# A change to a kernel

A Trainium2 kernel in Tile for eight cores. Each change is traced through the code before it is run; then its result is given, and at the end why.

## The inputs

From the reference program:

~~~python
D_MODEL = 2048
BATCH = 1
SEQ = 512
DEPTH = 1
HEAD_DIM = 64
N_HEADS_TOTAL = D_MODEL // HEAD_DIM
N_HEADS_A = N_HEADS_TOTAL // 4
N_KV_A = N_HEADS_A // 4
N_HEADS_B = N_HEADS_TOTAL // 4
N_HEADS_C = N_HEADS_TOTAL // 2
BLOCK = 128
WINDOW_A = 128
DILATED_PAIRS = ((128, 1), (512, 4), (2048, 16))
N_BUCKETS = 32
T5_MAX_DIST = 2048
D_FF = 256 * (-(-(8 * D_MODEL // 3) // 256))
CONV_WIDTH = 3
EPS = 1e-6
NEG_INF = -1e30
A_Q = N_HEADS_A * HEAD_DIM
A_KV = N_KV_A * HEAD_DIM
B_W = N_HEADS_B * HEAD_DIM
C_W = N_HEADS_C * HEAD_DIM
IN_WIDTH = A_Q + 2 * A_KV + 3 * B_W + 3 * C_W
MIX_WIDTH = A_Q + B_W + C_W
kernel_name = "hymba_style_swa_stickbreak_dilated_convffn"
_drawn_inputs = setup_float32
def setup_float32(seed: int = 0) -> dict:
    key = jax.random.key(0)
    ks = jax.random.split(key, 20)
    f32 = jnp.float32
    def nrm(k, shape, scale):
        return jax.random.normal(k, shape, f32) * scale
    return {
        "x": nrm(ks[0], (BATCH, SEQ, D_MODEL), 1.0),
        "attn_norm": 1.0 + nrm(ks[1], (DEPTH, D_MODEL), 0.02),
        "w_in": nrm(ks[2], (DEPTH, D_MODEL, IN_WIDTH), D_MODEL ** -0.5),
        "a_q_gain": 1.0 + nrm(ks[3], (DEPTH, HEAD_DIM), 0.02),
        "a_k_gain": 1.0 + nrm(ks[4], (DEPTH, HEAD_DIM), 0.02),
        "a_sinks": nrm(ks[5], (DEPTH, N_HEADS_A), 0.5),
        "c_q_gain": 1.0 + nrm(ks[6], (DEPTH, HEAD_DIM), 0.02),
        "c_k_gain": 1.0 + nrm(ks[7], (DEPTH, HEAD_DIM), 0.02),
        "rel_bias_table": nrm(ks[8], (N_BUCKETS, N_HEADS_A + N_HEADS_C), 0.5),
        "mix_out_gain": 1.0 + nrm(ks[9], (DEPTH, MIX_WIDTH), 0.02),
        "w_out": nrm(ks[10], (DEPTH, MIX_WIDTH, D_MODEL), MIX_WIDTH ** -0.5),
        "ffn_norm": 1.0 + nrm(ks[11], (DEPTH, D_MODEL), 0.02),
        "w_up": nrm(ks[12], (DEPTH, D_MODEL, 2 * D_FF), D_MODEL ** -0.5),
        "conv_w": nrm(ks[13], (DEPTH, CONV_WIDTH, 2 * D_FF), CONV_WIDTH ** -0.5),
        "conv_b": nrm(ks[14], (DEPTH, 2 * D_FF), 0.02),
        "w_down": nrm(ks[15], (DEPTH, D_FF, D_MODEL), D_FF ** -0.5),
    }
def setup_float32(seed=0):
    import zlib
    import numpy as np
    out = dict(_drawn_inputs(seed))
    spreads = {}
    factors = {'a_q_gain': 6.564,
     'a_k_gain': 8.0,
     'a_sinks': 57.318,
     'c_q_gain': 5.033,
     'c_k_gain': 5.436,
     'mix_out_gain': 3.636,
     'ffn_norm': 5.068,
     'conv_b': 5.098}
    for name, (base, spread) in spreads.items():
        noise = np.random.default_rng([zlib.crc32(name.encode()), seed]).standard_normal(out[name].shape)
        drawn = base * np.exp(spread * noise) if base else spread * noise
        out[name] = __import__('jax').numpy.asarray(drawn.astype(out[name].dtype))
    for name, factor in factors.items():
        out[name] = (out[name] * factor).astype(out[name].dtype)
    return out
def setup_inputs():
    return {k: jnp.asarray(v).astype(jnp.bfloat16) for k, v in setup_float32(0).items()}
~~~

## The kernel

This version passes the check below. Parts that the changes do not touch are left out, as marked.

~~~python
import math
import numpy as np
import ml_dtypes
import concourse.bass as bass
import concourse.tile as tile
from concourse import mybir
F32, BF, HF = mybir.dt.float32, mybir.dt.bfloat16, mybir.dt.float16
ACT = mybir.ActivationFunctionType
OP = mybir.AluOpType
GROUP = [list(range(8))]
EIGHT = ("core_a", "core_b", "hbm")
EPS = 1e-6
def input_shard_spec():
    return {
        "w_out": (None, None, EIGHT),
        "w_down": (None, None, EIGHT),
        "a_sinks": (None, EIGHT),
        "ffn_norm": (None, EIGHT),
    }
def _bucket(d):
    d = np.maximum(d, 0)
    large = 16 + (np.log(np.maximum(d, 1).astype(np.float32) / np.float32(16)) / np.float32(math.log(128.0))
                  * np.float32(16)).astype(np.int32)
    return np.where(d < 16, d, np.minimum(large, 31))
# ... lines 25 to 48 left out
def kernel(tc, ins, outs):
# ... lines 50 to 57 left out
    with ExitStack() as top, ExitStack() as whole:
        pool = lambda **kw: top.enter_context(tc.tile_pool(**kw))
        cons = pool(name="cons", bufs=1)
        psum = top.enter_context(tc.psum_pool(name="psum", bufs=1))
        work = pool(name="work", bufs=3)
        def bank(tag, bufs):
            def get(shape, dt=F32):
                return psum.tile(shape, dt, name="p" + tag, tag=tag, bufs=bufs)
            return get
        pa, pb, pc = bank("a", 2), bank("b", 3), bank("c", 3)
        E = mybir.EngineType
        manual = lambda: tc.manual_schedule(engines={E.PE, E.Activation, E.DVE, E.Pool})
        def behind(ins, first, cls=mybir.DependencyClass.Sync):
            tc.add_manual_dep(ins.ins, first.ins.name, mybir.DependencyInfo(cls, mybir.DependencyReason.DATA),
                              reason="order")
        long = pool(name="long", bufs=1)
        attp = tc.tile_pool(name="att", bufs=1, side="right")
        att = attp.__enter__()
        p1 = tc.tile_pool(name="p1", bufs=1)
# ... lines 77 to 79 left out
        def load(**kw):
            paced.append(nc.sync.dma_start(**kw))
            if len(paced) > 3:
                behind(paced[-1], paced[-4])
            return paced[-1]
        z0 = long.tile([128, 12288], BF, name="z0", tag="z")
        xn = [z0[:, t * 2048:(t + 1) * 2048] for t in range(4)]
        an = cons.tile([16, 128], BF, name="an")
        c16 = cons.tile([128, 768], HF, name="c16")
        cbf = cons.tile([128, 384], BF, name="cbf")
        oh = cons.tile([32, 640], BF, name="oh")
        lm = cons.tile([3, 640], F32, name="lm")
# ... lines 92 to 98 left out
        def load_in(name, *segs, step=16):
            w = p1c.tile([128, 16, sum(n for _, n in segs)], BF, name=name)
            dst = 0
            for src, n in segs:
                for k in range(0, 16, step):
                    load(out=w[:, k:k + step, dst:dst + n], in_=wv[:, k:k + step, bass.ds(src, n)])
                dst += n
            return w
        const(oh[:], ohn, "oht")
        const(lm[:], lmn, "lmt")
        w_cq = load_in("w_cq", (2304 + pid * 128, 128), step=8)
        const(cbf[:, 128:384], cbn[:, 128:384].copy(), "cbu")
        const(c16[:], c16n, "c16t")
        w_ck = load_in("w_ck", (3328 + pid * 128, 128), step=8)
        w_abq = load_in("w_abq", (pid * 64, 64), (768 + pid * 64, 64))
        w_abk = load_in("w_abk", (512 + kv * 64, 64), (1280 + pid * 64, 64))
        w_v = load_in("w_v", (4352 + pid * 128, 128), (640 + kv * 64, 64), (1792 + pid * 64, 64))
        wo = att.tile([128, 16, 256], BF, name="wo")
# ... lines 117 to 120 left out
        xres = att.tile([128, 4, 256], BF, name="xres")
        load(out=xres[:], in_=x[:, bass.ds(pid * 256, 256)].rearrange("(t p) c -> p t c", p=128))
        wuv = w_up.rearrange("(k p) c -> p k c", p=128)
        def load_up(w, dst, src, n, step=4):
            return [load(out=w[:, k:k + step, dst:dst + n], in_=wuv[:, k:k + step, bass.ds(src + pid * 704, n)])
                    for k in range(0, 16, step)]
        wu1 = long.tile([128, 16, 640], BF, name="wu1")
        load_up(wu1, 0, 0, 384)
        load_up(wu1, 384, 5632, 256)
        wu2 = long.tile([128, 16, 768], BF, name="wu2", tag="z")
        load_up(wu2, 0, 384, 320)
        ident, tri, ones, strict, big, flip = (c16[:, i * 128:(i + 1) * 128] for i in range(6))
        tab = cons.tile([32, 3], BF, name="tab")
        sm = cons.tile([36, 128], BF, name="sm")
        sink = cons.tile([128, 1], BF, name="sink")
        sinkf = cons.tile([128, 1], F32, name="sinkf")
        cv = cons.tile([8, 768], BF, name="cv")
        c32 = cons.tile([128, 256], F32, name="c32")
        identb, blk, ind = cbf[:, 0:128], cbf[:, 128:256], cbf[:, 256:384]
        ident32, ones32 = c32[:, 0:128], c32[:, 128:256]
        epsc = cons.tile([128, 1], F32, name="epsc")
        mhalf = cons.tile([128, 12], F32, name="mhalf")
        gan = cons.tile([128, 16], BF, name="gan")
        strip = att.tile([128, 3, 512], F32, name="strip")
        vec = cons.tile([3, 640], F32, name="vec")
        vecd = dram.tile([3, 640], F32, name="vecd")
        col = cons.tile([128, 36], F32, name="col")
        qg = cons.tile([128, 2], F32, name="qg")
        colv = cons.tile([128, 6, 8], F32, name="colv")
        mixv = cons.tile([128, 4], F32, name="mixv")
        xT = p1c.tile([128, 16, 512], BF, name="xT")
        kC = att.tile([128, 512], HF, name="kC")
        qC = [att.tile([128, 512], HF, name=f"qC{h}") for h in range(2)]
        kAB = att.tile([128, 512], HF, name="kAB")
        qA = att.tile([128, 512], HF, name="qA")
        qB = att.tile([128, 512], HF, name="qB")
        nqB = att.tile([128, 512], HF, name="nqB")
        v = att.tile([128, 4, 2, 256], HF, name="v")
        gCt = [att.tile([128, 8, 130], F32, name=f"gC{h}") for h in range(2)]
        gC = [g[:].bitcast(BF) for g in gCt]
        gABt = [att.tile([128, 8, 132], F32, name=f"gAB{h}") for h in range(2)]
        gAB = [g[:].bitcast(BF) for g in gABt]
        payCt = [att.tile([128, 130], F32, name=f"payC{h}") for h in range(2)]
        payABt = [att.tile([128, 132], F32, name=f"payAB{h}") for h in range(2)]
        sq2 = [att.tile([128, 256], BF, name=f"sq2{h}") for h in range(4)]
        payXt = [long.tile([128, 129], F32, name=f"payX{t}") for t in range(4)]
        gXt = [long.tile([128, 2, 8, 129], F32, name=f"gX{h}") for h in range(2)]
        gX = [g[:].bitcast(BF) for g in gXt]
        x1 = long.tile([128, 4, 256], F32, name="x1")
        spare = gXt[1][:].rearrange("p a b c -> p (a b c)")
        junk = spare[:, 0:1024].bitcast(BF)
        sp = [[att.tile([128, 256], HF, name=f"sp{h}{j}") for j in range(4)] for h in range(2)]
        aB = [[att.tile([128, 256], HF, name=f"aB{h}{j}") for j in range(4)] for h in range(2)]
        with manual():
# ... lines 175 to 199 left out
            def keep_warm(n, a):
                for i in range(n):
                    nc.tensor.matmul(warm[:], lhsT=a[:, 0:128], rhs=a[:, 0:512], start=True, stop=True)
            keep_warm(8, zero)
            ssq = cons.tile([128, 4, 3], F32, name="ssq")
            def square(t, act, i, a, b):
                if act:
                    nc.scalar.activation(junk[:, a:b], xn[t][:, a:b], ACT.Square, accum_out=ssq[:, t, i:i + 1])
                else:
                    nc.vector.tensor_tensor_reduce(junk[:, a:b], xn[t][:, a:b], xn[t][:, a:b], 1.0, 0.0,
                                                   OP.mult, OP.add, ssq[:, t, i:i + 1])
            def turn_x(t, k0, act):
                ps = (pc if act else pa)([128, 8, 128], BF)
                for k in range(8):
                    nc.tensor.transpose(ps[:, k, :], xn[t][:, (k0 + k) * 128:(k0 + k + 1) * 128], identb)
                dst = xT[:, k0:k0 + 8, t * 128:(t + 1) * 128]
                if act:
                    nc.scalar.activation(dst, ps[:], ACT.Copy)
                else:
                    nc.vector.tensor_copy(dst, ps[:])
            def gain(e, w, k0, k1, a=0, b=128):
                e.tensor_tensor(w[:, k0:k1, a:b].bitcast(HF), w[:, k0:k1, a:b],
                                gan[:, k0:k1].unsqueeze(2).broadcast_to([128, k1 - k0, b - a]), OP.mult)
            for t in range(4):
                turn_x(t, 0, False)
                turn_x(t, 8, True)
                if t == 0:
                    ps = pb([128, 16], BF)
                    nc.tensor.transpose(ps[:], an[:], identb[0:16, 0:16])
                    nc.vector.tensor_copy(gan[:], ps[:])
                keep_warm(2 if t < 3 else 7, xn[0])
                if t < 3:
                    square(t, True, 0, 0, 512)
                    square(t, False, 1, 512, 768)
            one2 = cons.tile([2, 128], BF, name="one2")
            nc.vector.memset(one2[:], 1.0)
            for t in range(3):
                square(t, True, 2, 768, 2048)
            square(3, True, 0, 768, 2048)
            nc.vector.memset(ssq[:, 3, 1:2], 0.0)
            gain(nc.vector, w_cq, 0, 8)
            gain(nc.vector, w_cq, 8, 16)
            for a, b in ((0, 512), (512, 640)):
                ps = pb([3, b - a])
                nc.tensor.matmul(ps[:], lhsT=tab[:], rhs=oh[:, a:b], start=True, stop=True)
                nc.vector.tensor_tensor(vec[:, a:b], ps[:], lm[:, a:b], OP.add)
            nc.gpsimd.tensor_copy(sm[32:36, 64:128], sm[32:36, 0:64])
            nc.gpsimd.dma_start(out=vecd[:], in_=vec[:])
            square(3, False, 2, 0, 768)
            gain(nc.vector, w_ck, 0, 8)
            gain(nc.vector, w_ck, 8, 16)
            val = cons.tile([128, 4, 2], F32, name="val")
            vhl = cons.tile([128, 4, 2, 2], BF, name="vhl")
            rows2 = spare[0:2, 1536:2048].bitcast(BF).rearrange("p (a b) -> p a b", a=2)
            rbc = spare[:, 1024:1536]
            def row_norms():
                m = work.tile([128, 4], F32, name="m", tag="w0", bufs=12)
                nc.vector.tensor_reduce(m[:], ssq[:], mybir.AxisListType.X, OP.add)
                nc.vector.tensor_scalar(m[:], m[:], 1.0 / 2048, EPS, OP.mult, OP.add)
                nc.vector.tensor_scalar(val[:, :, 0], m[:], EPS, None, OP.mult)
                ln = work.tile([128, 4], F32, name="ln", tag="w0", bufs=12)
                nc.scalar.activation(ln[:], m[:], ACT.Ln)
                nc.scalar.activation(val[:, :, 1], ln[:], ACT.Exp, scale=-0.5)
                nc.vector.tensor_copy(vhl[:, :, :, 0], val[:])
                nc.vector.tensor_tensor(vhl[:, :, :, 1], val[:], vhl[:, :, :, 0], OP.subtract)
            def row_turn():
                for i in range(2):
                    ps = pb([2, 512])
                    for t in range(4):
                        nc.tensor.matmul(ps[:, t * 128:(t + 1) * 128], lhsT=vhl[:, t, i, :], rhs=identb, start=True, stop=True)
                    nc.scalar.activation(rows2[:, i, :], ps[:], ACT.Copy)
            def row_spread():
                ps = pb([128, 512])
                nc.tensor.matmul(ps[:], lhsT=one2[:], rhs=rows2[:, 1, :], start=True, stop=True)
                nc.scalar.activation(rbc, ps[:], ACT.Copy)
            base = vecd[:]
            skew = bass.AP(tensor=base.tensor, offset=base.offset, ap=[[1, 128], [640, 3], [1, 512]])
            nc.gpsimd.dma_start(out=strip[:], in_=skew)
            nc.gpsimd.tensor_copy(c32[:, 0:128], ident)
            nc.gpsimd.tensor_copy(c32[:, 128:256], ones)
            nc.gpsimd.tensor_copy(sinkf[:], sink[:])
            class Proj:
                def __init__(self, w, bank=pa):
                    self.w, self.k = w, 0
                    self.ps = bank([128, 512])
                def run(self, n):
                    for k in range(self.k, self.k + n):
                        nc.tensor.matmul(self.ps[:], lhsT=self.w[:, k, :].bitcast(HF), rhs=xT[:, k, :], start=(k == 0), stop=(k == 15))
                    self.k += n
            def norm_sq(ps, rows):
                sq = work.tile([128, 512], BF, name="sq", tag="w1", bufs=8)
                nc.scalar.activation(sq[0:rows], ps[0:rows], ACT.Square)
                return sq
            def norm_out(dst, ps, sq, gain, rows, rev):
                ms = pc([128, 512])
                nc.tensor.matmul(ms[0:rows], lhsT=blk[0:rows, 0:rows], rhs=sq[0:rows], start=True, stop=False)
                nc.tensor.matmul(ms[0:rows], lhsT=one2[:, 0:rows], rhs=rows2[:, 0, :], start=False, stop=True)
                rs = work.tile([128, 512], F32, name="rs", tag="w2", bufs=5)
                nc.scalar.activation(rs[0:rows], ms[0:rows], ACT.Ln)
                nc.scalar.activation(rs[0:rows], rs[0:rows], ACT.Exp, scale=-0.5)
                for d, a, b in dst:
                    f = (lambda t: t.rearrange("p (i q) -> p i q", i=4)) if rev else (lambda t: t)
                    o = f(d)[:, :, ::-1] if rev else d
                    nc.vector.scalar_tensor_tensor(o, f(ps[a:b]), gain[a:b], f(rs[a:b]), OP.mult, OP.mult)
            class Soft:
                def __init__(self, q, k, strip_h, i, lo, sinks):
                    self.n = n = (i + 1 - lo) * 128
                    self.lo, self.i, self.sinks = lo, i, sinks
                    self.strip_h = strip_h
                    s = self.s = pb([128, n])
                    nc.tensor.matmul(s[:], lhsT=q[:, i * 128:(i + 1) * 128], rhs=k[:, lo * 128:(i + 1) * 128],
                                     start=True, stop=True)
                def exps(self):
                    n, s, sinks, strip_h = self.n, self.s, self.sinks, self.strip_h
                    neg = work.tile([128, 512], F32, name="neg", tag="w2", bufs=5)
                    st = self.st = work.tile([128, 4], F32, name="st", tag="w0", bufs=12)
                    nc.vector.tensor_tensor_reduce(neg[:, 0:n], s[:], strip_h[:, 512 - n:512], 1.0, -3e38, OP.add, OP.max, st[:, 0:1])
                    if sinks:
                        nc.vector.tensor_scalar(st[:, 1:2], st[:, 0:1], sinkf[:], -1.0, OP.max, OP.mult)
                    else:
                        nc.vector.tensor_scalar(st[:, 1:2], st[:, 0:1], -1.0, None, OP.mult)
                    p = self.p = work.tile([128, 512], HF, name="p", tag="w3", bufs=4)
                    nc.scalar.activation(p[:, 0:n], neg[:, 0:n], ACT.Exp, bias=st[:, 1:2], accum_out=st[:, 2:3])
                    if sinks:
                        nc.scalar.activation(st[:, 3:4], sinkf[:], ACT.Exp, bias=st[:, 1:2])
                def scale(self):
                    st = self.st
                    if self.sinks:
                        nc.vector.tensor_tensor(st[:, 2:3], st[:, 2:3], st[:, 3:4], OP.add)
                    ri = work.tile([128, 1], F32, name="ri", tag="w0", bufs=12)
                    nc.vector.reciprocal(ri[:], st[:, 2:3])
                    fr = self.fr = work.tile([128, 128], HF, name="fr", tag="w1", bufs=8)
                    nc.vector.tensor_scalar(fr[:], flip, ri[:], None, OP.mult)
                def turn(self):
                    p, n, fr = self.p, self.n, self.fr
                    self.ps = pc([128, n])
                    for j in range(n // 128):
                        nc.tensor.matmul(self.ps[:, j * 128:(j + 1) * 128], lhsT=p[:, j * 128:(j + 1) * 128], rhs=fr[:],
                                         start=True, stop=True)
                def keep(self, act):
                    self.pt = att.tile([128, self.n], HF, name="pt", tag=f"pt{self.n}", bufs=4)
                    if act:
                        nc.scalar.activation(self.pt[:], self.ps[:], ACT.Copy)
                    else:
                        nc.vector.tensor_copy(self.pt[:], self.ps[:])
            class Values:
                def __init__(self, t):
                    self.t = t
                    self.ps = pa([128, 2, 2, 64])
                    for k in range(16):
                        nc.tensor.matmul(self.ps[:].rearrange("p a b c -> p (a b c)"), lhsT=xT[:, k, t * 128:(t + 1) * 128],
                                         rhs=w_v[:, k, :].bitcast(HF), start=(k == 0), stop=(k == 15))
                def keep(self):
                    r = val[:, self.t, 1:2]
                    nc.vector.tensor_scalar(v[:, self.t, :, 0:64], self.ps[:, :, 0, :], r, None, OP.mult)
                    nc.scalar.activation(v[:, self.t, :, 192:256], self.ps[:, :, 1, :], ACT.Copy, scale=r)
            def span(hh, j):
                return max(hh * 256, j * 128), hh * 256 + 256
            def stick_z(hh, j):
                a, b = span(hh, j)
                z = pc([128, b - a])
                nc.tensor.matmul(z[:], lhsT=kAB[:, j * 128:(j + 1) * 128], rhs=qB[:, a:b], start=True, stop=True)
                return z
            def stick_l(hh, j, z):
                a, b = span(hh, j)
                az = work.tile([128, 512], F32, name="az", tag="w2", bufs=5)
                nc.scalar.activation(az[:, 0:b - a], z[:], ACT.Abs)
                nc.scalar.activation(az[:, 0:b - a], az[:, 0:b - a], ACT.Exp, scale=-1.0)
                nc.scalar.activation(az[:, 0:b - a], az[:, 0:b - a], ACT.Ln, bias=1.0)
                return az
            def stick_sp(hh, j, z, az):
                a, b = span(hh, j)
                o = a - hh * 256
                nc.vector.scalar_tensor_tensor(sp[hh][j][:, o:256], z[:], 0.0, az[:, 0:b - a], OP.max, OP.add)
                if j >= 2 * hh:
                    nc.vector.tensor_tensor(sp[hh][j][:, o:o + 128], sp[hh][j][:, o:o + 128], strict, OP.mult)
            def stick_e(hh, j):
                a, b = span(hh, j)
                o = a - hh * 256
                e = pb([128, 256])
                nc.tensor.matmul(e[:, o:256], lhsT=kAB[:, j * 128:(j + 1) * 128], rhs=nqB[:, a:b], start=True, stop=False)
                if j >= 2 * hh:
                    nc.tensor.matmul(e[:, o:o + 128], lhsT=ident, rhs=big, start=False, stop=False)
                for jj in range(j + 1, 2 * hh + 2):
                    oo = span(hh, jj)[0] - hh * 256
                    nc.tensor.matmul(e[:, oo:256], lhsT=ones, rhs=sp[hh][jj][:, oo:256], start=False, stop=False)
                nc.tensor.matmul(e[:, o:256], lhsT=tri, rhs=sp[hh][j][:, o:256], start=False, stop=True)
                nc.scalar.activation(aB[hh][j][:, o:256], e[:, o:256], ACT.Exp, scale=-1.0)
            cq = Proj(w_cq)
            gain(nc.gpsimd, w_abk, 0, 16)
            gain(nc.gpsimd, w_v, 0, 16)
            nc.gpsimd.dma_start(out=cv[0:6, 0:704],
                                in_=ins["conv_w"][0].rearrange("i (h c) -> (i h) c", h=2)[:, bass.ds(pidg * 704, 704)])
            nc.gpsimd.dma_start(out=cv[6:8, 0:704],
                                in_=ins["conv_b"].rearrange("o (h c) -> (o h) c", h=2)[:, bass.ds(pidg * 704, 704)])
            nc.gpsimd.tensor_copy(cv[:, 704:768], cv[:, 640:704])
            cq.run(16)
            row_norms()
            sq_q = norm_sq(cq.ps, 128)
            ck = Proj(w_ck)
            gain(nc.vector, w_abq, 0, 8)
            gain(nc.vector, w_abq, 8, 16)
            ck.run(6)
            row_turn()
            ck.run(6)
            ps = pb([128, 36], BF)
            nc.tensor.transpose(ps[:], sm[:], identb[0:36, 0:36])
            nc.vector.tensor_copy(col[:], ps[:])
            nc.vector.tensor_scalar(qg[:], col[:, 32:36:2], 0.125, None, OP.mult)
            row_spread()
            norm_out([(qC[0][0:64], 0, 64), (qC[1][64:128], 64, 128)], cq.ps, sq_q, qg[:, 0:1], 128, True)
            ck.run(4)
            sq_k = norm_sq(ck.ps, 128)
            abq = Proj(w_abq, pb)
            abq.run(3)
            norm_out([(kC[:], 0, 128)], ck.ps, sq_k, col[:, 33:34], 128, False)
            abq.run(13)
            nc.vector.scalar_tensor_tensor(qB[64:128], abq.ps[64:128], 0.125, rbc[64:128], OP.mult, OP.mult)
            sq_q = norm_sq(abq.ps, 64)
        if True:
            abk = Proj(w_abk)
            gain(nc.vector, w_v, 0, 16, 128, 192)
            gain(nc.vector, w_v, 0, 16, 192, 256)
            start_c = lambda i, h: lambda: Soft(qC[h], kC, strip[:, 1 + h, :], i, 0, False)
            start_a = lambda i: lambda: Soft(qA, kAB, strip[:, 0, :], i, max(0, i - 1), True)
            soft, start = [], [f for hh in range(2) for f in
                               [start_c(i, h) for i in (2 * hh, 2 * hh + 1) for h in range(2)] + [start_a(2 * hh), start_a(2 * hh + 1)]]
            def begin(u):
                if u < 12:
                    soft.append(start[u]())
            zs, ls = {}, {}
            begin(0)
            abk.run(4)
            soft[0].exps()
            norm_out([(qA[0:64], 0, 64)], abq.ps, sq_q, qg[:, 1:2], 64, True)
            begin(1)
            nc.gpsimd.tensor_scalar(nqB[64:128], qB[64:128], -1.0, None, OP.mult)
            abk.run(4)
            soft[1].exps()
            begin(2)
            soft[0].scale()
            sticks = [[(0, 1), (0, 0)], [], [(1, 3)], [(1, 2)], [(1, 1)], [(1, 0)]]
            def step(u, fill, n=None, early=False, mid=None):
                soft[u].turn()
                if u + 2 < 12:
                    soft[u + 2].exps()
                if early:
                    fill()
                begin(u + 3)
                if u + 1 < 12:
                    soft[u + 1].scale()
                if mid:
                    mid()
                if n is not None:
                    stage = lambda m: sticks[m] if 0 <= m < 6 else []
                    for s in stage(n):
                        zs[s] = stick_z(*s)
                    for s in stage(n - 2):
                        stick_sp(*s, zs[s], ls[s])
                    for s in stage(n - 1):
                        ls[s] = stick_l(*s, zs[s])
                    for s in stage(n - 3):
                        stick_e(*s)
                if not early:
                    fill()
                soft[u].keep(u % 3 == 1)
            vals = []
            def value(t):
                vals.append(Values(t))
                if len(vals) > 1:
                    vals[-2].keep()
            step(0, lambda: abk.run(8))
            nc.vector.tensor_tensor(kAB[64:128], abk.ps[64:128], rbc[64:128], OP.mult)
            sq_k = norm_sq(abk.ps, 64)
            value(0)
            norm_out([(kAB[0:64], 0, 64)], abk.ps, sq_k, col[:, 35:36], 64, False)
            step(1, lambda: value(1), early=True)
            step(2, lambda: None, 0)
        def mix_c(hh):
            o = pa([128, 256])
            for i in (0, 1):
                for h in range(2):
                    for j in range(2 * hh + i + 1):
                        nc.tensor.matmul(o[:, i * 128:(i + 1) * 128], lhsT=v[:, j, 0, h * 128:(h + 1) * 128],
                                         rhs=soft[6 * hh + 2 * i + h].pt[:, j * 128:(j + 1) * 128], start=(h == 0 and j == 0),
                                         stop=(h == 1 and j == 2 * hh + i))
            return o
        def mix_ab(hh):
            o = pa([128, 256])
            for i in (0, 1):
                q = 2 * hh + i
                for j in range(q + 1):
                    nc.tensor.matmul(o[:, i * 128:(i + 1) * 128], lhsT=v[:, j, 1, 128:256],
                                     rhs=aB[hh][j][:, i * 128:(i + 1) * 128], start=(j == 0), stop=False)
                lo = max(0, q - 1)
                for j in range(lo, q + 1):
                    nc.tensor.matmul(o[:, i * 128:(i + 1) * 128], lhsT=v[:, j, 1, 0:128],
                                     rhs=soft[6 * hh + 4 + i].pt[:, (j - lo) * 128:(j - lo + 1) * 128], start=False, stop=(j == q))
            return o
        def mixed(o, pay, gain, sq):
            nc.scalar.activation(sq[:], o[:], ACT.Square)
            nc.vector.tensor_scalar(pay[:, 0:128].bitcast(BF), o[:], gain, None, OP.mult)
        def send(cc, n, dst, src, stats, sq, width):
            if stats:
                st = pb([128, 2, width])
                for t in range(2):
                    nc.tensor.matmul(st[:, t, :], lhsT=sq[:, t * 128:(t + 1) * 128],
                                     rhs=ind[:, 0:2] if width == 2 else ind[:, 2:3], start=True, stop=True)
                nc.scalar.activation(src[:, 128:128 + 2 * width], st[:].rearrange("p a b -> p (a b)"), ACT.Copy)
            inc = cc.remote_dma_broadcast_einops(dst[:], src[:], remote_sem=cc.sems[n], repeat="R p f -> S p R f")
            return inc, cc.last_trigger
        last_exp = []
        def token_scale(name, g, n, width, act):
            r = long.tile([128, n], F32, name=name)
            nc.vector.tensor_reduce(r[:], g.rearrange("p r f -> p f r"), mybir.AxisListType.X, OP.add)
            if act:
                nc.vector.tensor_scalar(r[:], r[:], 1.0 / width, None, OP.mult)
                nc.scalar.activation(r[:], r[:], ACT.Ln, bias=epsc[:])
                last_exp.append(nc.scalar.activation(r[:], r[:], ACT.Exp, scale=-0.5))
            else:
                nc.vector.tensor_scalar(r[:], r[:], 1.0 / width, EPS, OP.mult, OP.add)
                nc.gpsimd.tensor_tensor(r[:], r[:], mhalf[:, 0:n], OP.pow)
            return r
        class Out:
            def __init__(self, hh):
                self.hh = hh
                self.pc, self.pab = {}, {}
            def rc(self, act):
                self.rC = token_scale(f"rC{self.hh}", gCt[self.hh][:, :, 128:130], 2, 1024, act)
            def rab(self, act):
                self.rAB = token_scale(f"rAB{self.hh}", gABt[self.hh][:, :, 128:132], 4, 512, act)
            def c_mm(self, t, bank):
                hh = self.hh
                ps = self.pc[t] = bank([128, 256])
                for k in range(8):
                    nc.tensor.matmul(ps[:], lhsT=gC[hh][:, k, t * 128:(t + 1) * 128], rhs=wo[:, k, :], start=(k == 0), stop=(k == 7))
            def c_add(self, t):
                i = 2 * self.hh + t
                nc.vector.scalar_tensor_tensor(x1[:, i, :], self.pc[t][:], self.rC[:, t:t + 1], xres[:, i, :], OP.mult, OP.add)
            def ab_mm(self, t, *banks):
                hh = self.hh
                ps = self.pab[t] = [bank([128, 256]) for bank in banks]
                for k in range(8):
                    for b in range(2):
                        nc.tensor.matmul(ps[b][:], lhsT=gAB[hh][64 * b:64 * b + 64, k, t * 128:(t + 1) * 128],
                                         rhs=wo[64 * b:64 * b + 64, 8 + k, :], start=(k == 0), stop=(k == 7))
            def ab_add(self, t):
                xt = x1[:, 2 * self.hh + t, :]
                for b in range(2):
                    nc.vector.scalar_tensor_tensor(xt, self.pab[t][b][:], self.rAB[:, 2 * t + b:2 * t + b + 1], xt, OP.mult, OP.add)
                jk = work.tile([128, 256], BF, name="jk", tag="w1", bufs=8)
                nc.scalar.activation(jk[:], xt, ACT.Square, accum_out=payXt[2 * self.hh + t][:, 128:129])
            def turn(self, cc, n, t):
                hh = self.hh
                pay = payXt[2 * hh + t]
                ps = pb([128, 2, 128])
                for h in range(2):
                    nc.tensor.transpose(ps[:, h, :], x1[:, 2 * hh + t, h * 128:(h + 1) * 128], ident32)
                nc.vector.tensor_scalar(pay[:, 0:64].bitcast(BF), ps[:, 0, :], col[:, 0:1], None, OP.mult)
                nc.scalar.activation(pay[:, 64:128].bitcast(BF), ps[:, 1, :], ACT.Copy, scale=col[:, 1:2])
                dst = gXt[hh][:, t]
                inc = cc.remote_dma_broadcast_einops(dst, pay[:], remote_sem=cc.sems[n], repeat="R p f -> S p R f")
                cc.wait_inc(cc.sems[n], inc, acquire=[dst])
                return cc.last_trigger
        outp = [Out(0), Out(1)]
# ... lines 565 to 568 left out
        tiles = [f for t in range(5) for f in ((gate_w(t), lambda i, t=t: colv[:, t, 2 * i:2 * i + 1]),
                                               (up_w(t), lambda i, t=t: colv[:, t, 2 * i + 1:2 * i + 2]))]
        tiles.append((lambda k: wu2[:, k, 256:384], lambda i: mixv[:, i:i + 1]))
        turns = [0]
        def up(hh, m):
            turns[0] += 1
            ps = (pa if turns[0] % 5 < 2 else pb)([128, 256])
            for k in range(16):
                nc.tensor.matmul(ps[:].rearrange("p (t q) -> p t q", t=2), lhsT=tiles[m][0](k), rhs=gX[hh][:, :, k // 2, (k % 2) * 128:(k % 2) * 128 + 128],
                                 start=(k == 0), stop=(k == 15))
            return ps
        def row_scale(hh, act, part=3, r=None):
            if part & 1:
                r = token_scale(f"r2{hh}", gXt[hh][:, :, :, 128].rearrange("p t r -> p r t"), 2, 2048, act)
            if part == 1:
                return r
            ps = pc([128, 256])
            for t in range(2):
                dg = work.tile([128, 128], F32, name="dg", tag="w1", bufs=8)
                nc.vector.tensor_scalar(dg[:], ident32, r[:, t:t + 1], None, OP.mult)
                nc.tensor.matmul(ps[:, t * 128:(t + 1) * 128], lhsT=ones32, rhs=dg[:], start=True, stop=True)
            nc.vector.tensor_copy(r2b[:, hh * 256:hh * 256 + 256], ps[:])
        def conv_a(hh, m, ps):
            tap = tiles[m][1]
            o = 4 + hh * 256
            nc.vector.tensor_tensor(U[:, m, o:o + 256], ps[:], r2b[:, o - 4:o + 252], OP.mult)
            c = work.tile([128, 256], BF, name="c", tag="w1", bufs=8)
            nc.scalar.activation(c[:], U[:, m, o:o + 256], ACT.Identity, bias=tap(3), scale=tap(2))
            return c
        def conv_b(hh, m, c):
            tap = tiles[m][1]
            o = 4 + hh * 256
            nc.vector.scalar_tensor_tensor(c[:], U[:, m, o - 1:o + 255], tap(1), c[:], OP.mult, OP.add)
            nc.vector.scalar_tensor_tensor(c[:], U[:, m, o - 2:o + 254], tap(0), c[:], OP.mult, OP.add)
            return c
        def conv(hh, m, ps):
            return conv_b(hh, m, conv_a(hh, m, ps))
        gates = {}
        def act_piece(cc, n0, hh, m, c):
            t = m // 2
            if m % 2 == 0 and m < 10:
                s = gates[hh] = work.tile([128, 256], BF, name="s", tag="w1", bufs=8)
                nc.scalar.activation(s[:], c[:], ACT.Silu)
                return
            if m < 10:
                a = work.tile([128, 256], BF, name="a", tag="w1", bufs=8)
                nc.vector.tensor_tensor(a[:], gates[hh][:], c[:], OP.mult)
            else:
                s = work.tile([128, 256], BF, name="s", tag="w1", bufs=8)
                nc.scalar.activation(s[64:128], c[0:64], ACT.Silu)
                a = work.tile([128, 128], BF, name="a5", tag="w1", bufs=8)
                for b in range(2):
                    nc.vector.tensor_tensor(a[64 * b:64 * b + 64], s[64:128, b * 128:b * 128 + 128],
                                            c[64:128, b * 128:b * 128 + 128], OP.mult)
            g = gact[hh][t]
            inc = cc.remote_dma_broadcast_einops(g[:], a[:], remote_sem=cc.sems[n0 + t], repeat="R p f -> S p R f")
            cc.wait_inc(cc.sems[n0 + t], inc, acquire=[g[:]])
        with tc.collective(replica_groups=GROUP, shared_outs=[g[0][:] for g in (gCt, gABt, gXt)] + [g[1][:] for g in (gCt, gABt)],
                           sems=6) as cc:
            def exchange(n, g, *a):
                inc, trig = send(cc, n, g, *a)
                cc.wait_inc(cc.sems[n], inc, acquire=[g[:]])
                return trig
            step(3, lambda: value(2), 1)
            o_c = mix_c(0)
            mixed(o_c, payCt[0], col[:, 2:3], sq2[0])
            step(4, lambda: None, 2)
            exchange(0, gCt[0], payCt[0], True, sq2[0], 1)
            step(5, lambda: value(3), 3)
            vals[-1].keep()
            o_ab = mix_ab(0)
            mixed(o_ab, payABt[0], col[:, 3:4], sq2[1])
            step(6, lambda: None, 4)
            trig = exchange(1, gABt[0], payABt[0], True, sq2[1], 2)
            ps = pb([128, 6, 8], BF)
            for t in range(6):
                nc.tensor.transpose(ps[:, t, :], cv[:, t * 128:(t + 1) * 128], identb[0:8, 0:8])
            nc.vector.tensor_copy(colv[:], ps[:])
            nc.gpsimd.tensor_copy(mixv[0:64], colv[0:64, 5, 0:8:2])
            nc.gpsimd.tensor_copy(mixv[64:128], colv[64:128, 5, 1:8:2])
            p1.__exit__(None, None, None)
            late = pool(name="late", bufs=1)
            gact = [[late.tile([128, 8, 256 if t < 5 else 128], BF, name=f"gact0{t}", tag=f"ga{t}") for t in range(6)]]
            U = late.tile([128, 11, 516], BF, name="U")
            r2b = late.tile([128, 512], F32, name="r2b")
            whole.enter_context(manual())
            if True:
                outp[0].rc(True)
                outp[0].c_mm(0, pb)
                outp[0].c_mm(1, pb)
                outp[0].c_add(0)
                outp[0].c_add(1)
                def mid():
                    outp[0].rab(True)
                    outp[0].ab_mm(0, pb, pa)
                    outp[0].ab_mm(1, pb, pa)
                    outp[0].ab_add(0)
                    outp[0].ab_add(1)
                    outp[0].turn(cc, 2, 0)
                    trigs.append(outp[0].turn(cc, 5, 1))
                trigs = []
                step(7, lambda: None, 5, mid=mid)
                trigX = trigs[0]
                step(8, lambda: None, 6)
                step(9, lambda: None, 7)
                step(10, lambda: None, 8)
                nc.gpsimd.memset(U[:, :, 0:4], 0.0)
                o_c = mix_c(1)
                mixed(o_c, payCt[1], col[:, 2:3], sq2[2])
                exchange(3, gCt[1], payCt[1], True, sq2[2], 1)
                r20 = row_scale(0, True, 1)
                ps = up(0, 0)
                row_scale(0, True, 2, r20)
                step(11, lambda: None)
                o_ab = mix_ab(1)
                mixed(o_ab, payABt[1], col[:, 3:4], sq2[3])
                exchange(4, gABt[1], payABt[1], True, sq2[3], 2)
                nxt = up(0, 1)
                behind(nc.scalar.preload_act_table_set("silu_and_others"), last_exp[-1])
                act_piece(None, 0, 0, 0, conv(0, 0, ps))
                ps = nxt
            for l in load_up(wu2, 384, 5632 + 256, 384) + load_up(wu2, 320, 5632 + 640, 64, step=16):
                behind(l, trigX)
        with tc.collective(replica_groups=GROUP, shared_outs=[gXt[1][:]] + [g[:] for g in gact[0]], sems=8) as cc:
            o1 = outp[1]
            for m in range(1, 11):
                nxt = up(0, m + 1) if m < 10 else None
                c = conv_a(0, m, ps)
                if m == 1:
                    o1.rc(False)
                    o1.rab(False)
                    o1.c_mm(0, pc)
                    o1.c_mm(1, pc)
                if m == 2:
                    o1.c_add(0)
# ... lines 704 to 720 left out
        gact.append([ffn.tile([128, 8, 256 if t < 5 else 128], BF, name=f"gact1{t}") for t in range(6)])
        wd = ffn.tile([128, 8, 6, 256], BF, name="wd")
# ... lines 723 to 731 left out
        fin = ffn.tile([128, 4, 256], BF, name="fin")
        gfin = [ffn.tile([128, 8, 256], BF, name=f"gfin{t}") for t in range(2)]
# ... lines 734 to 754 left out
                def gather(cc, n, ti):
                    inc = cc.remote_dma_broadcast_einops(gfin[ti][:], fin[:, ti, :], remote_sem=cc.sems[n], repeat="R p f -> S p R f")
                    cc.wait_inc(cc.sems[n], inc, acquire=[gfin[ti][:]])
                    nc.sync.dma_start(out=out[0, ti * 128:(ti + 1) * 128, :], in_=gfin[ti][:].rearrange("p a b -> p (a b)"))
                for ti in down(0, 6):
                    gather(cc, 6 + ti, ti)
        gfin += [late.tile([128, 8, 256], BF, name=f"gfin{t}", tag=f"ga{t}") for t in (2, 3)]
# ... lines 762 to 766 left out
~~~

## The check

Each version is built for the chip and then run in the instruction-level simulator with its race detector on. The run must end, and the outputs must be finite and agree with the reference within bounds. A version can fail by a data race, a semaphore race, a deadlock, NaN or inf, wrong values, a read of memory that it has not written, or a refusal by the build. The simulator fills memory that was never written with NaN and refuses most reads of bytes that still belong to an earlier tile. Tile gives a tile its slot at its first write; tiles of one tag take their slots in the order in which the code first writes them, while other ready work may be reordered; a deadlock over slots is found when the kernel is built. The race detector takes semaphore waits and drains, with what follows from them, as order. Queue order serves between TensorE's matmuls and transposes, except in the row-tile case below; on another engine it does not order a compute instruction's write after an earlier compute instruction's read, whatever the distance. It also counts as data races, when nothing orders them, two engines on one PSUM bank and 32-partition quadrant, reads included; two matmuls from different row tiles of one tiling mode into one bank and quadrant; and two Pool instructions in which different Q7 cores both read or both write the same 16 partitions, the cores being counted from each operand's start partition. A wait on an engine's compute instruction covers its earlier compute instructions. Most reads of SBUF or PSUM bytes last written under another tensor's name are refused, padding included.

## Change 1, to the kernel above

~~~diff
--- before.py
+++ after.py
@@ -279,28 +279,28 @@
             nc.gpsimd.tensor_copy(c32[:, 128:256], ones)
             nc.gpsimd.tensor_copy(sinkf[:], sink[:])
             class Proj:
-                def __init__(self, w, bank=pa):
-                    self.w, self.k = w, 0
-                    self.ps = bank([128, 512])
+                def __init__(self, w, lo, n, bank=pa):
+                    self.w, self.k, self.n, self.ts = w, 0, n, slice(lo, lo + n)
+                    self.ps = bank([128, n])
                 def run(self, n):
                     for k in range(self.k, self.k + n):
-                        nc.tensor.matmul(self.ps[:], lhsT=self.w[:, k, :].bitcast(HF), rhs=xT[:, k, :], start=(k == 0), stop=(k == 15))
+                        nc.tensor.matmul(self.ps[:], lhsT=self.w[:, k, :].bitcast(HF), rhs=xT[:, k, self.ts], start=(k == 0), stop=(k == 15))
                     self.k += n
-            def norm_sq(ps, rows):
-                sq = work.tile([128, 512], BF, name="sq", tag="w1", bufs=8)
-                nc.scalar.activation(sq[0:rows], ps[0:rows], ACT.Square)
-                return sq
-            def norm_out(dst, ps, sq, gain, rows, rev):
-                ms = pc([128, 512])
-                nc.tensor.matmul(ms[0:rows], lhsT=blk[0:rows, 0:rows], rhs=sq[0:rows], start=True, stop=False)
-                nc.tensor.matmul(ms[0:rows], lhsT=one2[:, 0:rows], rhs=rows2[:, 0, :], start=False, stop=True)
-                rs = work.tile([128, 512], F32, name="rs", tag="w2", bufs=5)
-                nc.scalar.activation(rs[0:rows], ms[0:rows], ACT.Ln)
-                nc.scalar.activation(rs[0:rows], rs[0:rows], ACT.Exp, scale=-0.5)
-                for d, a, b in dst:
-                    f = (lambda t: t.rearrange("p (i q) -> p i q", i=4)) if rev else (lambda t: t)
-                    o = f(d)[:, :, ::-1] if rev else d
-                    nc.vector.scalar_tensor_tensor(o, f(ps[a:b]), gain[a:b], f(rs[a:b]), OP.mult, OP.mult)
+                def square(self, rows):
+                    self.sq = work.tile([128, 512], BF, name="sq", tag="w1", bufs=8)
+                    nc.scalar.activation(self.sq[0:rows, 0:self.n], self.ps[0:rows], ACT.Square)
+                def norm(self, dst, gain, rows, rev):
+                    n = self.n
+                    ms = pc([128, n])
+                    nc.tensor.matmul(ms[0:rows], lhsT=blk[0:rows, 0:rows], rhs=self.sq[0:rows, 0:n], start=True, stop=False)
+                    nc.tensor.matmul(ms[0:rows], lhsT=one2[:, 0:rows], rhs=rows2[:, 0, self.ts], start=False, stop=True)
+                    rs = work.tile([128, 512], F32, name="rs", tag="w2", bufs=5)
+                    nc.scalar.activation(rs[0:rows, 0:n], ms[0:rows], ACT.Ln)
+                    nc.scalar.activation(rs[0:rows, 0:n], rs[0:rows, 0:n], ACT.Exp, scale=-0.5)
+                    for d, a, b in dst:
+                        f = (lambda t: t.rearrange("p (i q) -> p i q", q=128)) if rev else (lambda t: t)
+                        o = f(d[:, self.ts])[:, :, ::-1] if rev else d[:, self.ts]
+                        nc.vector.scalar_tensor_tensor(o, f(self.ps[a:b]), gain[a:b], f(rs[a:b, 0:n]), OP.mult, OP.mult)
             class Soft:
                 def __init__(self, q, k, strip_h, i, lo, sinks):
                     self.n = n = (i + 1 - lo) * 128
@@ -385,7 +385,7 @@
                     nc.tensor.matmul(e[:, oo:256], lhsT=ones, rhs=sp[hh][jj][:, oo:256], start=False, stop=False)
                 nc.tensor.matmul(e[:, o:256], lhsT=tri, rhs=sp[hh][j][:, o:256], start=False, stop=True)
                 nc.scalar.activation(aB[hh][j][:, o:256], e[:, o:256], ACT.Exp, scale=-1.0)
-            cq = Proj(w_cq)
+            cq = Proj(w_cq, 0, 512)
             gain(nc.gpsimd, w_abk, 0, 16)
             gain(nc.gpsimd, w_v, 0, 16)
             nc.gpsimd.dma_start(out=cv[0:6, 0:704],
@@ -395,8 +395,8 @@
             nc.gpsimd.tensor_copy(cv[:, 704:768], cv[:, 640:704])
             cq.run(16)
             row_norms()
-            sq_q = norm_sq(cq.ps, 128)
-            ck = Proj(w_ck)
+            cq.square(128)
+            ck = Proj(w_ck, 0, 512)
             gain(nc.vector, w_abq, 0, 8)
             gain(nc.vector, w_abq, 8, 16)
             ck.run(6)
@@ -407,17 +407,28 @@
             nc.vector.tensor_copy(col[:], ps[:])
             nc.vector.tensor_scalar(qg[:], col[:, 32:36:2], 0.125, None, OP.mult)
             row_spread()
-            norm_out([(qC[0][0:64], 0, 64), (qC[1][64:128], 64, 128)], cq.ps, sq_q, qg[:, 0:1], 128, True)
+            cq.norm([(qC[0][0:64], 0, 64), (qC[1][64:128], 64, 128)], qg[:, 0:1], 128, True)
             ck.run(4)
-            sq_k = norm_sq(ck.ps, 128)
-            abq = Proj(w_abq, pb)
-            abq.run(3)
-            norm_out([(kC[:], 0, 128)], ck.ps, sq_k, col[:, 33:34], 128, False)
-            abq.run(13)
-            nc.vector.scalar_tensor_tensor(qB[64:128], abq.ps[64:128], 0.125, rbc[64:128], OP.mult, OP.mult)
-            sq_q = norm_sq(abq.ps, 64)
+            ck.square(128)
+            HALF = [slice(0, 256), slice(256, 512)]
+            def finish_q(p, hh):
+                hs = HALF[hh]
+                nc.vector.scalar_tensor_tensor(qB[64:128, hs], p.ps[64:128], 0.125, rbc[64:128, hs], OP.mult, OP.mult)
+                p.square(64)
+            def finish_k(p, hh):
+                hs = HALF[hh]
+                nc.vector.tensor_tensor(kAB[64:128, hs], p.ps[64:128], rbc[64:128, hs], OP.mult)
+                p.square(64)
+            norm_q = lambda p: p.norm([(qA[0:64], 0, 64)], qg[:, 1:2], 64, True)
+            norm_k = lambda p: p.norm([(kAB[0:64], 0, 64)], col[:, 35:36], 64, False)
+            minus = lambda hh: nc.gpsimd.tensor_scalar(nqB[64:128, HALF[hh]], qB[64:128, HALF[hh]], -1.0, None, OP.mult)
+            abq = Proj(w_abq, 0, 256, pb)
+            abq.run(6)
+            ck.norm([(kC, 0, 128)], col[:, 33:34], 128, False)
+            abq.run(10)
+            finish_q(abq, 0)
         if True:
-            abk = Proj(w_abk)
+            abk = Proj(w_abk, 0, 256)
             gain(nc.vector, w_v, 0, 16, 128, 192)
             gain(nc.vector, w_v, 0, 16, 192, 256)
             start_c = lambda i, h: lambda: Soft(qC[h], kC, strip[:, 1 + h, :], i, 0, False)
@@ -429,12 +440,12 @@
                     soft.append(start[u]())
             zs, ls = {}, {}
             begin(0)
-            abk.run(4)
+            abk.run(8)
             soft[0].exps()
-            norm_out([(qA[0:64], 0, 64)], abq.ps, sq_q, qg[:, 1:2], 64, True)
+            norm_q(abq)
             begin(1)
-            nc.gpsimd.tensor_scalar(nqB[64:128], qB[64:128], -1.0, None, OP.mult)
-            abk.run(4)
+            minus(0)
+            abk.run(8)
             soft[1].exps()
             begin(2)
             soft[0].scale()
@@ -468,13 +479,15 @@
                 vals.append(Values(t))
                 if len(vals) > 1:
                     vals[-2].keep()
-            step(0, lambda: abk.run(8))
-            nc.vector.tensor_tensor(kAB[64:128], abk.ps[64:128], rbc[64:128], OP.mult)
-            sq_k = norm_sq(abk.ps, 64)
-            value(0)
-            norm_out([(kAB[0:64], 0, 64)], abk.ps, sq_k, col[:, 35:36], 64, False)
+            finish_k(abk, 0)
+            step(0, lambda: value(0))
+            norm_k(abk)
             step(1, lambda: value(1), early=True)
-            step(2, lambda: None, 0)
+            abq1 = Proj(w_abq, 256, 256)
+            step(2, lambda: abq1.run(16), 0)
+            finish_q(abq1, 1)
+            minus(1)
+            vals[-1].keep()
         def mix_c(hh):
             o = pa([128, 256])
             for i in (0, 1):
@@ -629,16 +642,20 @@
                 inc, trig = send(cc, n, g, *a)
                 cc.wait_inc(cc.sems[n], inc, acquire=[g[:]])
                 return trig
-            step(3, lambda: value(2), 1)
+            abk1 = Proj(w_abk, 256, 256)
+            step(3, lambda: abk1.run(16), 1)
+            norm_q(abq1)
+            finish_k(abk1, 1)
+            norm_k(abk1)
             o_c = mix_c(0)
             mixed(o_c, payCt[0], col[:, 2:3], sq2[0])
             step(4, lambda: None, 2)
             exchange(0, gCt[0], payCt[0], True, sq2[0], 1)
-            step(5, lambda: value(3), 3)
-            vals[-1].keep()
+            step(5, lambda: value(2), 3)
             o_ab = mix_ab(0)
             mixed(o_ab, payABt[0], col[:, 3:4], sq2[1])
-            step(6, lambda: None, 4)
+            step(6, lambda: value(3), 4)
+            vals[-1].keep()
             trig = exchange(1, gABt[0], payABt[0], True, sq2[1], 2)
             ps = pb([128, 6, 8], BF)
             for t in range(6):
~~~

### Trace

1. Hunks in order.
 - Proj, norm_sq and norm_out: Proj gains `lo, n` and allocates `bank([128, n])`; the two norm functions become its methods `square` and `norm`. Tags w1, w2 and the pc bank.
 - cq, ck: called with (0, 512).
 - abq becomes (0, 256, pb). `HALF`, `finish_q`, `finish_k`, `norm_q`, `norm_k` and `minus` are added. Buffers qB, kAB, qA, nqB and reads of rbc, rows2.
 - abk becomes (0, 256) in pa, with run(8) twice.
 - Steps 0 to 2: value(0) moves into step 0; abq1 (256, 256) in pa runs in step 2; `minus(1)` and an extra `vals[-1].keep()` follow.
 - In the first collective: abk1 in pa runs in step 3; norm_q, finish_k and norm_k follow; value(2) moves to step 5 and value(3) to step 6.

2. Shapes in the new methods. For n=512 and lo=0, `self.ts` is 0:512 and nothing differs from the old path. For n=256, ps is [128,256] fp32, 1 KiB of a 2 KiB bank. The moving operand is `xT[:, k, 256:512]`, 256 columns. In `norm`, `sq[0:rows, 0:n]` is exactly what `square` wrote, and `rs[..., 0:n]` is written by the Ln before it is read. With rev, `rearrange("p (i q) -> p i q", q=128)` gives i=2 at n=256 and i=4 at n=512, so the reversal stays inside blocks of 128, as `Soft` expects. `(kC, 0, 128)` passes the tile and `d[:, self.ts]` makes the AP. Closed.

3. Operand legality. finish_q reads ps[64:128] and rbc[64:128] and writes qB[64:128]: one PSUM tensor input, all starting at partition 64. finish_k is alike. `minus` is on Pool with SBUF on both sides, start partition 64 in and out, so the Q7 cores of minus(0) and minus(1) map alike. They also touch disjoint columns.

4. Are the first halves written before their readers? finish_q(abq,0) writes qB[64:128, 0:256]; norm_q(abq) writes qA[0:64, 0:256]; finish_k(abk,0) and norm_k(abk) write kAB columns 0:256 before step 1. The first attention-A score is `begin(4)` in step 1, reading qA 0:128 and kAB 0:128; `begin(5)` in step 2 reads kAB 0:256. stick_z(0,1) and (0,0) in step 2 read columns below 256. nqB's first half comes from minus(0). All inside the first half. The zero rows of qA, qB and nqB are set in left-out lines, and no changed line touches those rows.

5. Second halves. The first reader is stick_z(1,3) in step 4 (n=2), with kAB[:,384:512] and qB[:,384:512]. finish_q(abq1,1) stands after step 2; finish_k and norm_k of abk1 stand after step 3. All 128 rows of kAB there are written before step 4. stick_e(1,3) is at n=5, step 7, after minus(1). begin(10), Soft with i=2 and lo=1, is in step 7 and reads kAB 128:384 and qA 256:384; norm_q(abq1) precedes it.

6. Are rbc and rows2 still intact when read this late? Both are views of gXt[1]. The first collective shares `g[0]` of gCt, gABt, gXt and `g[1]` of only gCt, gABt; gXt[1] is first shared in the second collective. `outp[1].turn`, its sender, is not in the first either. junk uses columns 0:1024, apart from both. Intact.

7. Extra keep. After value(0) and value(1), vals holds two entries, and `vals[-1].keep()` after step 2 evacuates entry 1. In step 5 value(2) appends and calls `vals[-2].keep()`, which is entry 1 again. Does that read a PSUM tile whose slot was given away? The release depends on all accessors, so entry 1's slot stays held until this second keep. The bytes are unchanged, and the second write puts the same numbers into v[:,1]. mix_c(0) reads v[:,1] in between; Tile orders the rewrite after that read. Values are unaffected; slot occupancy needs a count.

8. pa, two slots, in first-write order: cq, ck, abk, V0, V1, abq1, abk1, mix_c(0), V2, mix_ab(0), V3. abk takes a slot after cq.norm. V0 takes one after ck.norm. V1 in step 1 needs abk free: norm_k(abk) stands before step 1. abq1 in step 2 needs V0 free: value(1) kept V0. abk1 in step 3 then needs abq1 free: its last reader is norm_q(abq1), written after step 3 but outside both manual contexts, and it does not need abk1. Now V1 and abk1 are held. mix_c(0) needs a slot while V1 is still held; abk1's last reader is norm_k(abk1), written before mix_c(0), so abk1's slot is free. mixed frees mix_c, V2 takes that slot, the second keep frees V1's, and mix_ab(0) takes it. V3 in step 6 follows mix_ab's mixed; value(3) then keeps V2.
 A strict rotation would give abk1 the slot of V1, whose second keep itself waits for mix_c's read of v[:,1], and mix_c takes its slot after abk1: a cycle. Slots, however, are taken from a free pool, so the abq1 slot serves abk1, and then mix_c.

9. pb, three slots. After abq: s0, s1, s2; norm_q(abq) comes before begin(1). In step 2, begin(5): one held. Step 3: s5 is consumed by `exps` before begin(6), so s6 alone is held. The stats tile of exchange(0) in step 4's wake joins s7. Step 5 holds s8 and at most two e tiles. Never above three.

10. pc, three slots. Step 2: soft2.ps, z(0,1), z(0,0): full until soft2.keep. Step 3 gives soft3.ps that slot until its keep. Then the new ms tiles of norm_q(abq1) and norm_k(abk1) each take the one remaining slot, freed by their Ln. Step 4: soft4.ps takes it, and stick_z(1,3) then waits for a release by stick_sp(0,1), written later. Does it stall for ever? stick_sp is on DVE and needs z(0,1) and the az of step 3, neither behind stick_z(1,3). This stretch lies under `if True:`, outside both manual contexts, and the stick_sp needs no new slot. It closes.

11. SBUF tags. w2, five slots: two az from step 3 are held to step 4; rs, rs and neg come and go one by one, so three suffice. w1, eight slots: abq1.sq is held from after step 2 to after step 3, beside an fr or two and abk1.sq. No squeeze.

12. Weights and xT after the move. abq1, abk1, V2 and V3 read w_abq, w_abk, w_v and xT up to step 6. `p1.__exit__` stands after exchange(1), itself after step 6 and `vals[-1].keep()`. gains are all written earlier: w_abq on DVE, w_abk on Pool, w_v on Pool and DVE before value(0).

13. v for the mixes: mix_c(0) and mix_ab(0) read j ≤ 1, kept after step 2 at latest. v[:,2] and v[:,3] are kept in step 6 and after it, ahead of mix_c(1).

14. PSUM sharing: finish_q has DVE reading abq's bank, then ScalarE squaring from it. The Trainium skill's PSUM page counts two engines' reads on one bank and quadrant as a collision; Tile serialises same-bank pairs of two engines within a tensor, and each tile owns its bank. The norm chain keeps both matmuls at SBUF partition 0, one row tile start. Semaphore counts and collective calls are not altered.

15. Weighing: no fault stands. The riskiest access is the repeated keep of V1, which holds a pa slot through mix_c(0); it is closed by norm_k(abk1) freeing the other slot first, and by the rewrite carrying equal values. What remains is the slot-choice policy. A pass is the forecast.

Verdict before the run: it passes the check (chance of passing: 82 in 100).

### Result

The version passed the check.

## Why change 1 passed

A near version read memory that it had not written, or went out of bounds:

~~~text
concourse.bass_interp.WorkerFailure: Worker process crashed during simulation: 1 (exit code 1), 2 (exit code 1), 3 (exit code 1), 4 (exit code 1), 5 (exit code 1), 6 (exit code 1), 7 (exit code 1), 8 (exit code 1)
Worker 1 raised RuntimeError: Attempt to read data for sbuf tensor kAB_190 (id: 40) accessed memory that's partially uninitialized
(The other workers' errors are in this exception's `raised`, and on stderr.)
~~~

From that version to this one:

~~~diff
--- before.py
+++ after.py
@@ -647,9 +647,9 @@
             norm_q(abq1)
             finish_k(abk1, 1)
+            norm_k(abk1)
             o_c = mix_c(0)
             mixed(o_c, payCt[0], col[:, 2:3], sq2[0])
             step(4, lambda: None, 2)
             exchange(0, gCt[0], payCt[0], True, sq2[0], 1)
-            norm_k(abk1)
             step(5, lambda: value(2), 3)
             o_ab = mix_ab(0)
~~~

The change writes kAB in halves. Rows 64:128 of columns 256:512 come from `finish_k(abk1, 1)`, rows 0:64 from `norm_k(abk1)`, which reaches `(kAB[0:64], 0, 64)` through `norm`. The place most easily broken is the first reader of the new half. `step(4, lambda: None, 2)` runs stage 2, `(1, 3)`; `span(1, 3)` is 384 to 512, so `stick_z` takes `lhsT=kAB[:, j * 128:(j + 1) * 128]`, columns 384:512 over all 128 partitions. The stick heads' own data sit in rows 64:128, but the matmul reads rows 0:64 as well.

In the passing version `norm_k(abk1)` stands before `step(4, ...)`, so both row ranges are written by then. The near version had it after `exchange(0, ...)`, behind step 4. `finish_k` had filled rows 64:128 only, and the simulator refused: "sbuf tensor kAB_190 ... accessed memory that's partially uninitialized". "Partially" fits half the rows unwritten; the message names the tensor, not the instruction, but `stick_z(1, 3)` is the only reader of kAB between the two places of `norm_k(abk1)`. Rule, from the message and the check: most reads of unwritten bytes are refused, a matmul operand's here among them, and a reader traced ahead of the writer gives Tile no dependency on that writer for the reader to wait on.

On a chip. No chip run of this version is shown, and a pass in the simulator leaves that open.

The trace in hindsight. The forecast was right, and step 5 decided it: it found `stick_z(1,3)` in step 4 as the first reader of the second half and saw that all 128 kAB rows are written by then, which the near version's message bears out. Step 10 is false in "This stretch lies under `if True:`": `step(4, ...)` stands in the body of the first `with tc.collective`, ahead of `whole.enter_context(manual())`; it is outside both manual contexts, as the step went on to say. The pass settles the slot doubts of steps 8 and 10: no deadlock came from the second keep of V1 or from `stick_z(1,3)` waiting for a pc slot. Step 4 leaned on left-out lines for the zero rows.

To carry over. When a projection is split into column halves and its pieces are moved later, find the first reader of the new half and compare every partition it takes with each writer's rows; a full-height matmul operand also needs the rows its own head does not use.
